# A change to a kernel

A Trainium2 kernel in raw Bass for eight cores. Each change is traced through the code before it is run; then its result is given, and at the end why.

## The inputs

From the reference program:

~~~python
D_MODEL = 1024
BATCH = 1
SEQ = 1024
DEPTH = 1
DEC_BATCH = 8
DEC_SEQ = 1
PAST_LEN = 1024
PAGE_SIZE = 128
HEAD_DIM = 64
W_MIX = D_MODEL
W_SB = W_MIX // 2
W_FOX = W_MIX - W_SB
H_SB = W_SB // HEAD_DIM
H_FOX = W_FOX // HEAD_DIM
N_HEADS = H_SB + H_FOX
D_FF = 4 * D_MODEL
N_META = 16
Q_BLOCK = 128
N_IN = 3 * W_SB + 3 * W_FOX + H_FOX
EPS = 1e-6
NEG = -1e30
FORGET_BIAS_INIT = 2.0
kernel_name = "hymba_stickbreaking_fox_decode_step"
_drawn_inputs = setup_inputs
def setup_inputs(seed: int = 0) -> dict:
    key = jax.random.key(seed)
    ks = jax.random.split(key, 24)
    n_pages = PAST_LEN // PAGE_SIZE
    n_used = DEC_BATCH * n_pages
    n_pool = n_used + (n_used + 3) // 4
    nrm = lambda k, shape, s=1.0: jax.random.normal(k, shape, jnp.float32) * s
    gain = lambda k, shape: 1.0 + nrm(k, shape, 0.05)
    page_table = jax.random.permutation(ks[5], n_pool)[:n_used].reshape(DEC_BATCH, n_pages).astype(jnp.int32)
    return {
        "x_prompt": nrm(ks[0], (BATCH, SEQ, D_MODEL)),
        "x_sample": nrm(ks[1], (DEC_BATCH, DEC_SEQ, D_MODEL)),
        "cache_k": nrm(ks[2], (DEPTH, n_pool, PAGE_SIZE, N_HEADS, HEAD_DIM)),
        "cache_v": nrm(ks[3], (DEPTH, n_pool, PAGE_SIZE, N_HEADS, HEAD_DIM)),
        "cache_logf": jax.nn.log_sigmoid(FORGET_BIAS_INIT + nrm(ks[4], (DEPTH, n_pool, PAGE_SIZE, H_FOX))),
        "page_table": page_table,
        "meta_tokens": nrm(ks[6], (N_META, D_MODEL)),
        "norm_attn": gain(ks[7], (DEPTH, D_MODEL)),
        "w_in": nrm(ks[8], (DEPTH, D_MODEL, N_IN), D_MODEL ** -0.5),
        "b_forget": FORGET_BIAS_INIT + nrm(ks[9], (DEPTH, H_FOX), 0.5),
        "q_norm": gain(ks[10], (DEPTH, HEAD_DIM)),
        "k_norm": gain(ks[11], (DEPTH, HEAD_DIM)),
        "out_norm_sb": gain(ks[12], (DEPTH, W_SB)),
        "out_norm_fox": gain(ks[13], (DEPTH, W_FOX)),
        "w_out": nrm(ks[14], (DEPTH, W_MIX, D_MODEL), W_MIX ** -0.5),
        "norm_mlp": gain(ks[15], (DEPTH, D_MODEL)),
        "w_up": nrm(ks[16], (DEPTH, D_MODEL, D_FF), D_MODEL ** -0.5),
        "w_down": nrm(ks[17], (DEPTH, D_FF, D_MODEL), D_FF ** -0.5),
    }
def setup_inputs(seed=0):
    import zlib
    import numpy as np
    out = dict(_drawn_inputs(seed))
    spreads = {}
    factors = {}
    for name, (base, spread) in spreads.items():
        noise = np.random.default_rng([zlib.crc32(name.encode()), seed]).standard_normal(out[name].shape)
        drawn = base * np.exp(spread * noise) if base else spread * noise
        out[name] = __import__('jax').numpy.asarray(drawn.astype(out[name].dtype))
    for name, factor in factors.items():
        out[name] = (out[name] * factor).astype(out[name].dtype)
    return out
~~~

## The kernel

This version passes the check below. Parts that the changes do not touch are left out, as marked.

~~~python
from contextlib import ExitStack
import numpy as np
import concourse.bass as bass
import concourse.mybir as mybir
from concourse.alu_op_type import AluOpType as ALU
F32 = mybir.dt.float32
F32R = mybir.dt.float32r
BF16 = mybir.dt.bfloat16
I32 = mybir.dt.int32
ACT = mybir.ActivationFunctionType
AX = mybir.AxisListType
CORES = 8
P = 128
D = 1024
KT = D // P
SEQ, META = 1024, 16
TP = META + SEQ
SAMPLE = TP
T = TP + 2
OWN = SEQ // CORES
NQ = OWN + 1
HD = 64
NH, H_FOX = 16, 8
PAIRS = NH // 2
SB_PAIRS = PAIRS // 2
GROUPS = 4
GW = D // GROUPS
NBLK = 9
PAGES, PAGE = 8, 128
FF = 4 * D
FT = FF // P
EPS = 1e-6
SCALE = HD ** -0.5
NEG = -1e30
BIG = float(2.0 ** 60)
CHUNKS = [(0, 348), (348, 696), (696, T)]
THIRD = 348
TZ = 3 * THIRD
RAW = 4
LATE = 16
RING = 4
CACHE = 6
LAST = 13
TILE = 32
TILES = P // TILE
Z_BANK, TURN_BANKS, OUT_BANK, JOB_BANKS = 0, (3, 7), 4, (5, 6)
WARM_BANK = 5
FRONT_BANKS = (0, 1, 2, 3, 4, 7)
FRONT_BLOCKS, ARRIVING = len(FRONT_BANKS), 5
GATED = GW + H_FOX
HALF = 4 * GATED
SUM_COL = GATED + 8
WARM_UP = 8
def first_query(block):
    return max(0, OWN - (P // CORES) * (block + 1))
TURN_FROM = first_query(3)
def key_jobs(p):
    return [("K", p, ci) for ci in range(len(CHUNKS))]
def norm_jobs(p):
    return [("N", p, ci) for ci in range(len(CHUNKS))]
def value_jobs(g, a, b):
    return [("V", g, blk) for blk in range(a, b)]
def out_jobs(*tiles):
    return [("O", i) for i in tiles]
FILL = {
# ... lines 66 to 83 left out
BEFORE_SCORES = {12: norm_jobs(7), 13: out_jobs(2)}
BEFORE_VALUES = {13: [("dec_shift",)] + out_jobs(3), 14: [("dec_pages", 1)], 15: out_jobs(7)}
JOBS = [(n, job) for n in sorted(FILL) for job in FILL[n] + BEFORE_SCORES.get(n, []) + BEFORE_VALUES.get(n, [])]
JOB = {job: i for i, (_, job) in enumerate(JOBS)}
BY_ACT = ("own_sum", "V", "q_sum", "N", "spread", "o_sum")
def emptied(job):
    act = job[0] in BY_ACT
    return sum((o[0] in BY_ACT) == act for _, o in JOBS[:JOB[job] + 1])
FIRST = [("x", 0), ("V", 0, 0), ("x", 1), ("x", 2), ("x", 3), ("V", 0, 1)] + [("x", k) for k in range(4, KT)]
STREAM = ([("q", 0), ("K", 0), ("q", 1), ("K", 1), ("q", 2),
# ... lines 94 to 96 left out
PLACE = {item: i for i, item in enumerate(STREAM)}
N_OUT = KT
LAG = 2
LATE_ORDER = [at for j in range(FT + LAG) for at in (("up", j), ("down", j - LAG)) if 0 <= at[1] < FT]
WEIGHTS = [item for item in STREAM if item[0] in "VKq"]
SPLITS = [("V", 0, 0), ("V", 0, 1)] + [s for s in STREAM if s[0] in "KV"]
SPLIT_AT = {-1: [("V", 0, 0), ("V", 0, 1), ("K", 0), ("K", 1)], 0: [("V", 1, 0), ("V", 1, 1)], 1: [("K", 2)], 3: [("K", 3)],
            4: [("V", 2, 0), ("V", 2, 1)], 5: [("K", 4)], 7: [("K", 5)], 8: [("V", 3, 0), ("V", 3, 1)], 9: [("K", 6)],
            11: [("K", 7)]}
EARLY_SPLITS = (3, 7)
assert [s for n in sorted(SPLIT_AT) for s in SPLIT_AT[n]] == SPLITS
SQUARES = 3
ACT_FRONT = [("hi", 0), ("square", 0), ("V", 0, 0), ("hi", 1), ("square", 1), ("hi", 2), ("square", 2), ("hi", 3), ("V", 0, 1),
             ("square", 3), ("hi", 4), ("square", 4), ("hi", 5), ("square", 5), ("hi", 6), ("hi", 7), ("square", 6), ("square", 7)]
DVE_FRONT = [("lo", 0), ("V", 0, 0), ("lo", 1), ("add", 1), ("lo", 2), ("add", 2), ("lo", 3), ("V", 0, 1), ("lo", 4), ("add", 3),
             ("lo", 5), ("add", 4), ("lo", 6), ("lo", 7), ("add", 5), ("add", 6), ("add", 7)]
def value_width(g):
    return GW if g else GATED
def split_place(b, item):
    at = item[2] * HALF if item[0] == "V" else 2 * HALF
    width = 4 * value_width(item[1]) if item[0] == "V" else D
    return slice(at, at + width)
def value_weights(b, g, k):
    at = k // 4 * HALF + k % 4 * value_width(g)
    return [b[n][:, at:at + value_width(g)] for n in ("w_hi", "w_lo")]
def split_source(b, item):
    if item[:2] == ("V", 0):
        return b["cache"][:, :, :].rearrange("p s n -> p (s n)")[:, item[2] * HALF:(item[2] + 1) * HALF]
    return b["raw"][:, PLACE[item] % RAW, 0:D]
def split_arrived(eng, s, item):
    if item[:2] == ("V", 0):
        eng.wait_ge(s["v0_in"][item[2]], 16)
    else:
        raw_ready(eng, s, PLACE[item])
def x_tile(b, k):
    if k < RAW:
        return b["raw"][:, k, :]
    return b["v"][:, :, :, :].rearrange("p g j n -> p (g j n)")[:, (k - RAW) * T:(k - RAW + 1) * T]
def second(b):
    return b["turned"][:, 1, :, :].rearrange("p j t -> p (j t)")[:, 0:T]
def square_of(b, k):
    if k % SQUARES == 2:
        return b["rstd"][:, :]
    if not k:
        return b["norm"][:, 0:T]
    return second(b) if k % SQUARES else b["w"][:, 0:T]
def split_count(item):
    return SPLITS.index(item) + 1
def split_before(item):
    if item[0] == "V":
        return JOB[("V", item[1] - 1, NBLK - 1)] + 1 if item[1] else 0
    return JOB[("K", item[1] - 1, len(CHUNKS) - 1)] + 1 if item[1] else 0
UNITS = [(which, half, page) for half in range(2) for which in "kv" for page in range(PAGES)]
KEY_PAGES_AT = {1: (0, [0, 1]), 2: (0, [2, 3]), 3: (0, [4]), 4: (0, [5]), 5: (0, [6, 7]), 10: (1, [0, 1]), 11: (1, [2, 3, 4]), 12: (1, [5, 6, 7])}
GATHERED_AT = {4: [("v", 0, 2), ("v", 0, 3)], 5: [("v", 0, 4)], 6: [("v", 0, 5), ("v", 0, 0)], 7: [("v", 0, 1), ("v", 0, 6), ("v", 0, 7)],
# ... lines 152 to 154 left out
def unit_slot(u):
    return u % CACHE if u < PAGES else u % PAGES
def unit_arrived(unit):
    u = UNITS.index(unit)
    return unit_slot(u), 16 * sum(unit_slot(o) == unit_slot(u) for o in range(u + 1))
def cache_slot(b, slot):
    if slot < CACHE:
        return b["cache"][:, slot, :]
    return b["a"][:, (slot - CACHE) * (D // 2):(slot - CACHE + 1) * (D // 2)]
def f(ap):
    return ap.bitcast(F32)
def bias_place(b, n):
    if n in (LAST, LAST + 2):
        return b["v"][:, 0, :, :].rearrange("p j n -> p (j n)")[:, 0:TZ]
    return b["decay"][:, :]
def page_logs(b):
    return b["o"][0:PAGES, :, :].rearrange("p k t -> p (k t)")[:, 0:PAGE * H_FOX]
def flat(ap):
    return ap.rearrange("p a b -> p (a b)")
class Memory:
    def __init__(self, nc, stack):
        self.nc, self.stack = nc, stack
    def buf(self, name, *shape, dtype=F32):
        return self.stack.enter_context(self.nc.sbuf_tensor("sb_" + name, [P, *shape], dtype))
    def sem(self, name):
        return self.stack.enter_context(self.nc.semaphore(name))
    def sems(self, name, n):
        return [self.sem(f"{name}{i}") for i in range(n)]
def decoder(nc, d):
    with ExitStack() as keep:
        m = Memory(nc, keep)
        ps = keep.enter_context(nc.psum_tensor("ps", [P, 8, 512], F32))
# ... lines 187 to 192 left out
                  v_out=m.sems("v_out", 2))
# ... lines 194 to 201 left out
def attention_phase(nc, d, b, s, m):
    b |= dict(
        w_hi=m.buf("w_hi", 2 * HALF + D, dtype=F32R), w_lo=m.buf("w_lo", 2 * HALF + D, dtype=F32R),
# ... lines 205 to 211 left out
        identb=m.buf("identb", P, dtype=BF16), gate_tok=m.buf("gate_tok", NBLK, H_FOX),
        rcol=m.buf("rcol", NBLK), rown=m.buf("rown", NQ), own_sq=m.buf("own_sq", NQ), q_sq=m.buf("q_sq", 2, NQ),
        qk_gain=m.buf("qk_gain", 2), bias=m.buf("bias", 1), lf_new=m.buf("lf_new", 1), own_col=m.buf("own_col", 1),
        page=m.buf("page", PAGES, dtype=I32), page_f=m.buf("page_f", PAGES), part_i=m.buf("part_i", 2, dtype=I32), page_id=m.buf("page_id", 1, dtype=I32),
        part=m.buf("part", 1), rows_f=m.buf("rows_f", 3, PAGES), rows=m.buf("rows", 2, PAGES, dtype=I32),
        lfp=m.buf("lfp", PAGES, H_FOX), mx=m.buf("mx", 2), nmx=m.buf("nmx", 2), den=m.buf("den", 2), rden=m.buf("rden", 2),
        dec_s=m.buf("dec_s", 2, PAGES, H_FOX), dec_sp=m.buf("dec_sp", PAGES, H_FOX), dec_t=m.buf("dec_t", PAGES + 1, H_FOX),
        dec_own=m.buf("dec_own", SB_PAIRS), dec_mx=m.buf("dec_mx", H_FOX), dec_m8=m.buf("dec_m8", 1),
        dec_m=m.buf("dec_m", H_FOX), after=m.buf("after", 2, PAGES, H_FOX), dec_den=m.buf("dec_den", 2, H_FOX), dec_rden=m.buf("dec_rden", H_FOX), new_w=m.buf("new_w", H_FOX), own_head=m.buf("own_head", H_FOX))
    b |= dict(o_sq=b["q"][:, 0:SB_PAIRS, :], on=b["q"][:, 0:SB_PAIRS, :])
    names = ("ones built filled copied x_sq x_hi x_lo summed gate_tok gate_proj h_own own_sq own_sum col_sums sums "
             "rstd rcol rown gate_biased gate_exp gate_cap gate_log gate decay_sum "
             "rows_out bias_in biased w_hi w_lo job act_empty dve_empty z e_done capped l_done softplus scanned x_done p_done "
             "mx nmx p_raw rden turn turn_act turn_dve pv o_moved q_sq q_norm q_done k_sq k_norm k_done ks_hi ks_lo "
             "qs_hi qs_lo own_in front_v front_moved ramp masks o_sq2 o_part o_root on "
             "rows cache_prod after dec_k dec_exp dec_cap dec_log "
             "dec_sp dec_w own_prod dec_mx dec_e dec_part dec_m dec_scaled dec_rden new_w on_fox").split()
    s |= {n: m.sem(n) for n in names}
    constants(nc, d, b, s)
    with nc.Block() as block:
        heads_sync(block, d, b, s)
        heads_pool(block, d, b, s)
        heads_scalar(block, b, s)
        heads_vector(block, b, s)
        heads_tensor(block, b, s)
def load_raw(sp, d, b, s, i):
    slot = i % RAW
    if STREAM[i][0] == "W":
        sp.dma_start(b["raw"][:, slot, 0:D], d["w_late"][STREAM[i][1]]).then_inc(s["raw_in"][slot], 16)
    else:
        sp.dma_start(b["raw"][:, slot, 0:D], d["w_first"][WEIGHTS.index(STREAM[i])]).then_inc(s["raw_in"][slot], 16)
def raw_ready(eng, s, i):
    eng.wait_ge(s["raw_in"][i % RAW], 16 * (i // RAW + 2))
def x_landed(s, k):
    return s["raw_in"][k] if k < RAW else s["x_in"][k - RAW]
def load_first(sp, d, b, s, item):
    if item[0] == "x":
        sp.dma_start(x_tile(b, item[1]), d["x_all"][item[1]]).then_inc(x_landed(s, item[1]), 16)
    else:
        sp.dma_start(split_source(b, item), d["w_v0"][item[2]]).then_inc(s["v0_in"][item[2]], 16)
N_LOADS, N_EARLY = 4, 3
def front_buffers(b):
    return b["a"][:, 0:KT * NQ], b["turned"][:, 0, :, :].rearrange("p j t -> p (j t)")[:, 0:TP], b["k"][:, 0:TP]
def warm_up(pe, b, times):
    for _ in range(times):
        pe.matmul(b["ps"][:, WARM_BANK, 0:P], b["ones"][:, :], b["ones"][:, :], start=True, stop=True)
def constants(nc, d, b, s):
    with nc.Block() as block:
        @block.sync
        def _(sp):
            sp.dma_start(b["gains"][:, :], d["gains"]).then_inc(s["first_loads"], 16)
            for item in FIRST[:N_EARLY]:
                load_first(sp, d, b, s, item)
        @block.gpsimd
        def _(pool):
            shapes = [(b["ident"][:, :], 0.0, 1, -1, ALU.not_equal, 1.0),
                      (b["ntri"][:, :], -1.0, 1, -1, ALU.is_ge, 0.0),
                      (b["later"][:, :], 1.0, 1, -1, ALU.is_gt, 0.0)]
            pool.iota(b["part_i"][:, 0:1], [[1, 1]], base=0, channel_multiplier=1).then_inc(s["built"], 1)
            for ap, start, _, _, _, _ in shapes:
                pool.memset(ap, start).then_inc(s["filled"], 1)
            pool.wait_ge(s["filled"], len(shapes))
            for ap, _, cm, step, op, fill in shapes:
                pool.affine_select(out=ap, in_=ap, compare_op=op, fill=fill, base=0, pattern=[[step, P]],
                                   channel_multiplier=cm).then_inc(s["built"], 1)
        @block.scalar
        def _(act):
            act.preload_act_table_set("natural_log_exp_and_others")
        @block.tensor
        def _(pe):
            pe.wait_ge(s["ones"], 1)
            warm_up(pe, b, WARM_UP)
        @block.vector
        def _(dve):
            dve.memset(b["ones"][:, :], 1.0).then_inc(s["ones"], 1)
            dve.memset(b["negones"][:, :], -1.0)
            dve.memset(b["one"][:, :], 1.0)
            dve.memset(b["eps"][:, :], EPS)
            dve.memset(b["blockones"][:, :], 0.0).then_inc(s["copied"], 1)
            dve.memset(b["decay"][:, TP:], NEG).then_inc(s["copied"], 1)
            dve.memset(b["own_head"][:, :], 0.0).then_inc(s["copied"], 1)
            dve.memset(b["norm"][:, T:], 0.0)
            dve.memset(f(b["ks"][:, :, T:]), 0.0)
            dve.wait_ge(s["copied"], 3)
            dve.memset(b["blockones"][0:HD, 0:HD], 1.0)
            dve.memset(b["blockones"][HD:P, HD:P], 1.0)
            dve.wait_ge(s["built"], 4)
            dve.tensor_copy(b["part"][:, :], b["part_i"][:, 0:1]).then_inc(s["copied"], 1)
            dve.tensor_copy(b["identb"][:, :], b["ident"][:, :])
            for tile in range(TILES):
                rows, at = slice(tile * TILE, (tile + 1) * TILE), tile * (TILE + H_FOX)
                dve.tensor_copy(b["own_head"][rows, :], b["ident"][rows, at:at + H_FOX])
def heads_sync(block, d, b, s):
    @block.sync
    def _(sp):
        for item in FIRST[N_EARLY:]:
            load_first(sp, d, b, s, item)
        sp.dma_start(b["page_id"][0:PAGES, :], d["pages"].rearrange("(p o) -> p o", o=1)).then_inc(s["id_in"], 16)
        sp.dma_start(b["page"][:, :], d["pages"].partition_broadcast(P)).then_inc(s["loads"], 16)
        sp.dma_start(b["own_col"][:, :], d["own_col"]).then_inc(s["loads"], 16)
        sp.dma_start(b["x_own"][:, :, :], d["x_own"]).then_inc(s["own_in"], 16)
        sp.dma_start(b["qk_gain"][:, :], d["qk_gain"]).then_inc(s["loads"], 16)
        sp.dma_start(b["bias"][0:H_FOX, :], d["b_forget"]).then_inc(s["loads"], 16)
        for i in range(len(STREAM)):
            before = STREAM[i - RAW] if i >= RAW else ("x", i)
            if before[0] == "x":
                sp.wait_ge(s["x_lo"], before[1] + 1)
                sp.wait_ge(s["x_sq"], before[1] + 1)
            elif before[0] == "q":
                sp.wait_ge(s["job"], JOB[before] + 1)
            elif before[0] == "W":
                sp.wait_ge(s["job"], JOB[("O", 2 * before[1] + 1)] + 1)
            else:
                sp.wait_ge(s["w_lo"], split_count(before))
            load_raw(sp, d, b, s, i)
            if STREAM[i] == ("W", RAW - 1):
                sp.wait_ge(s["job"], JOB[("K", PAIRS - 1, len(CHUNKS) - 1)] + 1)
            for late in range(*LATE_AT.get(STREAM[i], (0, 0))):
                load_late(sp, d, b, s, late)
LATE_AT = {("W", RAW - 1): (0, 6), ("W", 5): (6, 10), ("W", 6): (10, 12), ("W", 7): (12, LATE)}
def late_tile(b, i):
    return b["late"][:, i % LATE * D:(i % LATE + 1) * D]
def load_late(sp, d, b, s, i):
    sp.dma_start(late_tile(b, i), d["w_late"][N_OUT + i]).then_inc(s["late_in"][i % LATE], 16)
def heads_pool(block, d, b, s):
    @block.gpsimd
    def _(pool):
        def gather(u):
            which, half, page = UNITS[u]
            slot, _ = unit_arrived(UNITS[u])
            earlier = [o for o in range(u) if unit_slot(o) == slot]
            if half and which == "k":
                pool.wait_ge(s["job"], JOB[("dec_out", 0)] + 1)
            elif earlier:
                pool.wait_ge(s["dec_k"], half * PAGES + UNITS[earlier[-1]][2] + 1)
            elif slot >= CACHE:
                pool.wait_ge(s["scanned"], NH // 2)
            pool.indirect_dma_start(
                cache_slot(b, slot), None, d["cache_k" if which == "k" else "cache_v"],
                bass.IndirectOffsetOnAxis(ap=b["rows"][:, half, page:page + 1], axis=0)).then_inc(
                    s["cache_in"][slot], 16)
        def bias(n):
            place = bias_place(b, n)
            if n == NH // 2:
                pool.wait_ge(s["rows_out"], 16)
            elif n == LAST:
                pool.wait_ge(s["pv"], LAST - 1)
                pool.wait_ge(s["v_out"][0], 64)
                pool.memset(place[:, TP:], NEG)
            elif n == LAST + 1:
                pool.wait_ge(s["mx"], LAST - NH // 2)
            else:
                pool.wait_ge(s["mx"], n - NH // 2 - (n == LAST + 2))
            pool.dma_start(place[:, 0:TP], d["decay_rows"][n - NH // 2].partition_broadcast(P)).then_inc(s["bias_in"], 16)
            pool.wait_ge(s["bias_in"], 16 * (n - NH // 2 + 1))
            pool.tensor_tensor(place[:, 0:TP], place[:, 0:TP], b["mask_fox"][:, 0:TP], ALU.add).then_inc(s["biased"], 1)
        def keys_out(p):
            if p < SB_PAIRS:
                pool.wait_ge(s["dve_empty"], emptied(("K", p, 2)))
            else:
                pool.wait_ge(s["k_done"], p - SB_PAIRS + 1)
            pool.dma_start(d["k_out"][p], b["k"][:, 0:SAMPLE + 1]).then_inc(s["k_out"], 16)
        def values_out(g):
            pool.wait_ge(s["act_empty"], emptied(("V", g, NBLK - 1)))
            pool.dma_start(d["v_out"][g, 0:SEQ].rearrange("(j p) n -> p j n", p=P), b["v"][:, g % 2, 0:NBLK - 1, :]
                           ).then_inc(s["v_out"][g % 2], 16)
            pool.dma_start(d["v_out"][g, SEQ:], b["v"][0:META + 1, g % 2, NBLK - 1, :]).then_inc(s["v_out"][g % 2], 16)
        _, ramp, _ = front_buffers(b)
        pool.wait_ge(s["id_in"], 16)
        pool.indirect_dma_start(page_logs(b), None, d["cache_logf"],
                                bass.IndirectOffsetOnAxis(ap=b["page_id"][0:PAGES, :], axis=0)).then_inc(s["lf_in"], 16)
        pool.iota(ramp.bitcast(I32), [[1, TP]], base=0, channel_multiplier=0).then_inc(s["built"], 1)
        pool.wait_ge(s["w_lo"], split_count(("V", 0, 1)))
        pool.wait_ge(s["rows"], 1)
        for u in range(CACHE):
            gather(u)
        pool.wait_ge(s["gate"], 1)
        pool.dma_start(d["nl_out"], second(b)[0:H_FOX, 0:SAMPLE + 1]).then_inc(s["nl_out"], 16)
        pool.wait_ge(s["decay_sum"], 1)
        pool.dma_start(d["decay_rows"], b["decay"][0:H_FOX, 0:TP]).then_inc(s["rows_out"], 16)
        values_out(0)
        keys_out(0)
        for n in range(NH):
            if n == 2:
                bias(NH // 2)
            elif NH // 2 <= n < LAST:
                bias(n + 1)
            if n % 2 == 0 and n < 6:
                keys_out(n // 2 + 1)
            if n == 3:
                gather(CACHE)
                gather(CACHE + 1)
            for which, half, page in GATHERED_AT.get(n, ()):
                gather(UNITS.index((which, half, page)))
            if n % 2 == 1 and 7 <= n < 14:
                keys_out(n // 2 + 1)
            if n in (3, 7, 11):
                values_out(n // 4 + 1)
            if n in (12, 13):
                bias(n + 2)
        pool.wait_ge(s["nl_out"], 16)
        pool.wait_ge(s["k_out"], 16 * PAIRS)
        for i in range(2):
            pool.wait_ge(s["v_out"][i], 32 * GROUPS // 2)
def thirds(x):
    return x[:, 0:TZ].rearrange("p (c n) -> p c n", n=THIRD)
def row_sums(psf):
    return psf[:, 0:T]
def column_sums(ps):
    return ps[:, FRONT_BANKS[0], SUM_COL:SUM_COL + NBLK]
def front_values(ps, blk):
    return ps[:, FRONT_BANKS[blk], 0:GATED]
def heads_scalar(block, b, s):
    ps, psf = b["ps"], b["psf"]
    gain, eps, one = b["gains"], b["eps"], b["one"]
    own_sq, _, _ = front_buffers(b)
    @block.scalar
    def _(act):
        def split_high(item):
            split_arrived(act, s, item)
            if split_before(item):
                act.wait_ge(s["job"], split_before(item))
            act.activation(b["w_hi"][:, split_place(b, item)], split_source(b, item), ACT.Copy).then_inc(s["w_hi"], 1)
        def gate_columns(blk, rows, bank):
            act.activation(b["gate_tok"][0:rows, blk, :], bank[0:rows, GW:GATED], ACT.Copy, scale=b["rcol"][0:rows, blk:blk + 1])
        def empty(job):
# ... lines 438 to 441 left out
            if kind == "own_sum":
                act.activation(b["rown"][:, :], bank[:, 0:NQ], ACT.Ln, scale=1.0 / D, bias=eps[:, :]
                               ).then_inc(s["act_empty"], 1)
                act.wait_ge(s["act_empty"], emptied(job))
                act.activation(b["rown"][:, :], b["rown"][:, :], ACT.Exp, scale=-0.5).then_inc(s["rown"], 1)
            elif kind == "V":
                _, g, blk = job
                rows = P if blk < NBLK - 1 else T - SEQ
                if blk == 0 and g >= 2:
                    act.wait_ge(s["pv"], 4 * (g - 1))
                    act.wait_ge(s["v_out"][g % 2], 32 * (g // 2))
                if not g:
                    gate_columns(blk, rows, bank)
                act.activation(b["v"][0:rows, g % 2, blk, :], bank[0:rows, 0:GW], ACT.Copy,
                               scale=b["rcol"][0:rows, blk:blk + 1]).then_inc(s["act_empty"], 1)
            elif kind == "q_sum":
                act.activation(flat(b["q_sq"][:, :, :]), bank[:, 0:2 * NQ], ACT.Ln, scale=1.0 / HD, bias=eps[:, :]
                               ).then_inc(s["act_empty"], 1)
            elif kind == "N":
                t0, t1 = CHUNKS[job[2]]
                act.activation(b["norm"][:, t0:t1], bank[:, 0:t1 - t0], ACT.Ln, scale=1.0 / HD, bias=eps[:, :]
                               ).then_inc(s["act_empty"], 1)
            elif kind == "o_sum":
                act.activation(b["o_root"][:, :], bank[:, 0:NQ], ACT.Ln, scale=2.0 / D, bias=eps[:, :]
                               ).then_inc(s["act_empty"], 1)
                act.wait_ge(s["act_empty"], emptied(job))
                act.activation(b["o_root"][:, :], b["o_root"][:, :], ACT.Exp, scale=-0.5).then_inc(s["o_root"], 1)
            elif kind == "spread":
                if job[1]:
                    act.wait_ge(s["dec_k"], PAGES)
                act.activation(b["q_spread"][:, :], bank, ACT.Copy).then_inc(s["act_empty"], 1)
        def queries_high(p, h):
            at, other = slice(h * HD, (h + 1) * HD), slice((1 - h) * HD, (2 - h) * HD)
            act.activation(b["qs"][at, h, 0, :], b["q"][at, p, 0:OWN], ACT.Copy).then_inc(s["qs_hi"], 1)
            act.activation(b["qs"][other, h, 0, :], b["q"][at, p, 0:OWN], ACT.Copy).then_inc(s["qs_hi"], 1)
        def own_keys_high(p, h):
            at = slice(h * HD, (h + 1) * HD)
            if h == 0:
                keys_ready(p)
            act.activation(b["ks"][at, h, 0:T], b["k"][at, :], ACT.Copy).then_inc(s["ks_hi"], 1)
        def keys_high(p, h):
            queries_high(p, h)
            own_keys_high(p, h)
        def root_keys(p):
            act.wait_ge(s["act_empty"], emptied(("N", p, len(CHUNKS) - 1)))
            act.activation(b["norm"][:, 0:T], b["norm"][:, 0:T], ACT.Exp, scale=-0.5).then_inc(s["k_norm"], 1)
        def weights_of(n):
            h = n % 2
            act.wait_ge(s["z"], n + 1)
            act.wait_ge(s["nmx"], n - 7)
            act.activation(b["w"][:, 0:TP], b["w"][:, 0:TP], ACT.Exp, bias=b["nmx"][:, h:h + 1],
                           accum_out=b["den"][:, h:h + 1]).then_inc(s["p_raw"], 1)
        def turned_low(n):
            if n == 1:
                act.wait_ge(s["nl_out"], 16)
            if n > 1:
                act.wait_ge(s["pv"], n // 2 * 2)
            act.wait_ge(s["turn"], 3 * n + 1)
            act.activation(b["turned"][:, n % 2, 0:4, TURN_FROM:], ps[:, TURN_BANKS[0], :].rearrange("p (j t) -> p j t", j=4)[:, :, TURN_FROM:],
                           ACT.Copy).then_inc(s["turn_act"], 1)
        def turned_tail(n):
            act.wait_ge(s["turn"], 3 * n + 3)
            act.activation(b["turned"][0:META, n % 2, NBLK - 1, :], ps[0:META, TURN_BANKS[0], 0:P], ACT.Copy
                           ).then_inc(s["turn_act"], 1)
        def out_moved(p):
            act.wait_ge(s["pv"], 2 * p + 2)
            act.activation(b["o"][:, p, 0:OWN], ps[:, OUT_BANK, 0:OWN], ACT.Copy).then_inc(s["o_moved"], 1)
        def queries_ready(p):
            if p >= SB_PAIRS:
                act.wait_ge(s["q_done"], (p - SB_PAIRS) // 2 + 1)
            else:
                act.wait_ge(s["dve_empty"], emptied(("q", p)))
        def keys_ready(p):
            if p >= SB_PAIRS:
                act.wait_ge(s["k_done"], p - SB_PAIRS + 1)
            else:
                act.wait_ge(s["dve_empty"], emptied(("K", p, 2)))
        def front_empty(blk):
            if blk >= ARRIVING:
                gate_columns(blk, P, front_values(ps, blk))
            act.activation(b["v"][:, 0, blk, :], front_values(ps, blk)[:, 0:GW], ACT.Copy, scale=b["rcol"][:, blk:blk + 1]
                           ).then_inc(s["front_moved"], 1)
# ... lines 524 to 539 left out
        act.wait_ge(s["col_sums"], 1)
        act.activation(b["rcol"][:, :], column_sums(ps), ACT.Ln, scale=1.0 / D, bias=eps[:, :]).then_inc(s["rcol"], 1)
        act.wait_ge(s["rcol"], 1)
        act.activation(b["rcol"][:, :], b["rcol"][:, :], ACT.Exp, scale=-0.5).then_inc(s["rcol"], 1)
# ... lines 544 to 555 left out
        act.wait_ge(s["sums"], 1)
        act.activation(b["rstd"][:, :], row_sums(psf), ACT.Ln, scale=1.0 / D, bias=eps[:, :]).then_inc(s["rstd"], 1)
        act.wait_ge(s["rstd"], 1)
        act.activation(b["rstd"][:, :], b["rstd"][:, :], ACT.Exp, scale=-0.5).then_inc(s["rstd"], 1)
# ... lines 560 to 563 left out
        act.activation(b["a"][0:H_FOX, 0:T], ps[0:H_FOX, 0:3, :].rearrange("p b n -> p (b n)")[:, 0:T], ACT.Identity,
                       bias=b["bias"][0:H_FOX, :]).then_inc(s["gate_biased"], 1)
        act.wait_ge(s["gate_biased"], 1)
        act.activation(b["w"][0:H_FOX, 0:T], b["a"][0:H_FOX, 0:T], ACT.Exp, scale=-1.0).then_inc(s["gate_exp"], 1)
        act.wait_ge(s["gate_cap"], 1)
        act.activation(b["w"][0:H_FOX, 0:T], b["w"][0:H_FOX, 0:T], ACT.Ln, bias=one[0:H_FOX, :]).then_inc(s["gate_log"], 1)
        queries_ready(0)
        keys_high(0, 0)
        split_high(SPLIT_AT[-1][3])
        keys_high(0, 1)
        for n in range(LAST):
# ... lines 575 to 577 left out
            if not fox:
                act.wait_ge(s["z"], n + 1)
                if n == 0:
                    act.wait_ge(s["gate"], 1)
                act.activation(thirds(b["a"]), ps[:, 0:3, 0:THIRD], ACT.Exp).then_inc(s["e_done"], 1)
                act.wait_ge(s["capped"], n + 1)
                act.activation(b["a"][:, 0:TZ], b["a"][:, 0:TZ], ACT.Ln, bias=one[:, :]).then_inc(s["l_done"], 1)
                for job in mine[:min(first, 1)]:
                    empty(job)
                for item in SPLIT_AT.get(n, ()) if n in EARLY_SPLITS else ():
                    split_high(item)
                for job in mine[1:first]:
                    empty(job)
                act.wait_ge(s["x_done"], n + 1)
                act.activation(b["w"][:, 0:TP], b["w"][:, 0:TP], ACT.Exp).then_inc(s["p_done"], 1)
            else:
                weights_of(n)
            if n == 8:
                act.wait_ge(s["dve_empty"], emptied(("dec_stick",)))
                act.activation(b["dec_s"][:, 0], b["dec_s"][:, 0], ACT.Exp).then_inc(s["dec_w"], 1)
            if n == 6:
                act.wait_ge(s["dec_k"], PAGES)
                act.activation(b["dec_sp"][:, :, :], b["dec_s"][:, 0], ACT.Exp).then_inc(s["dec_exp"], 1)
                act.wait_ge(s["dec_cap"], 1)
                act.activation(b["dec_sp"][:, :, :], b["dec_sp"][:, :, :], ACT.Ln, bias=one[:, :]).then_inc(s["dec_log"], 1)
            later, splits = mine[first:], () if n in EARLY_SPLITS else SPLIT_AT.get(n, ())
            new_keys = n % 2 == 1 and p + 1 < PAIRS
            if new_keys and p + 1 >= SB_PAIRS:
                last_norm = ("N", p + 1, len(CHUNKS) - 1)
                before = later.index(last_norm) + 1 if last_norm in later else 0
# ... lines 608 to 624 left out
            if n in (2, 4):
                g = n // 2 - 1
                act.wait_ge(s["dve_empty"], emptied(("q", 5 + 2 * g)))
                if g:
                    act.wait_ge(s["q_done"], 1)
                act.activation(b["q_sq"][:, :, :], b["q"][:, SB_PAIRS + 2 * g:SB_PAIRS + 2 * g + 2, :], ACT.Square
                               ).then_inc(s["q_sq"], 1)
            if n % 2 == 0 and SB_PAIRS <= p + 1 < PAIRS:
                act.wait_ge(s["dve_empty"], emptied(("K", p + 1, 2)))
                if p + 1 > SB_PAIRS:
                    act.wait_ge(s["k_done"], p + 1 - SB_PAIRS)
# ... lines 636 to 642 left out
            if n in (3, 5):
                act.wait_ge(s["act_empty"], emptied(("q_sum", n // 2 - 1)))
                act.activation(flat(b["q_sq"][:, :, :]), flat(b["q_sq"][:, :, :]), ACT.Exp, scale=-0.5
                               ).then_inc(s["q_norm"], 1)
            if n % 2:
                out_moved(p)
            if n == 9:
                act.wait_ge(s["dve_empty"], emptied(("dec_out", 0)))
                act.wait_ge(s["o_moved"], SB_PAIRS)
                act.activation(b["o_sq"][:, :, :], b["o"][:, 0:SB_PAIRS, :], ACT.Square).then_inc(s["o_sq2"], 1)
        queries_ready(7)
        queries_high(7, 0)
        weights_of(13)
        own_keys_high(7, 0)
        keys_high(7, 1)
        turned_low(13)
        turned_tail(13)
        weights_of(14)
        act.wait_ge(s["dve_empty"], emptied(("dec_shift",)))
        act.activation(b["dec_t"][:, :, :], b["dec_t"][:, :, :], ACT.Exp).then_inc(s["dec_e"], 1)
        out_moved(6)
        turned_low(14)
        turned_tail(14)
        weights_of(15)
        turned_low(15)
        turned_tail(15)
        out_moved(7)
def page_sums(b, half):
    return b["q_spread"][:, :] if half else cache_slot(b, 0)
def heads_vector(block, b, s):
    ps, psf = b["ps"], b["psf"]
    gain = b["gains"]
    own_sq, ramp_i, ramp = front_buffers(b)
    @block.vector
    def _(dve):
        def split_low(item):
            dve.wait_ge(s["w_hi"], split_count(item))
            dve.tensor_tensor(b["w_lo"][:, split_place(b, item)], split_source(b, item), f(b["w_hi"][:, split_place(b, item)]),
                              ALU.subtract).then_inc(s["w_lo"], 1)
        def empty(job):
            i = JOB[job]
# ... lines 684 to 745 left out
        def keys_low(p, h):
            at, other = slice(h * HD, (h + 1) * HD), slice((1 - h) * HD, (2 - h) * HD)
            dve.wait_ge(s["qs_hi"], 4 * p + 2 * h + 2)
            for out in (at, other):
                dve.tensor_tensor(b["qs"][out, h, 1, :], b["q"][at, p, 0:OWN], f(b["qs"][at, h, 0, :]), ALU.subtract
                                  ).then_inc(s["qs_lo"], 1)
            dve.wait_ge(s["ks_hi"], 2 * p + h + 1)
            dve.tensor_tensor(b["ks"][other, h, 0:T], b["k"][at, :], f(b["ks"][at, h, 0:T]), ALU.subtract).then_inc(s["ks_lo"], 1)
        def later_pages(x, which):
            sums = b["after"][:, which]
            dve.memset(sums[:, PAGES - 1, :], 0.0).then_inc(s["after"], 1)
            for page in range(PAGES - 2, -1, -1):
                dve.wait_ge(s["after"], which * PAGES + PAGES - 1 - page)
                dve.tensor_tensor(sums[:, page, :], sums[:, page + 1, :], x[:, page + 1, :], ALU.add).then_inc(s["after"], 1)
# ... lines 760 to 791 left out
        dve.memset(b["mask_fox"][:, TP:], NEG)
        dve.tensor_scalar(b["mask_sb"][:, 0:TP], ramp, b["own_col"][:, :], NEG, ALU.is_le, ALU.mult).then_inc(s["masks"], 1)
        dve.tensor_scalar(b["mask_fox"][:, 0:TP], ramp, b["own_col"][:, :], NEG, ALU.is_lt, ALU.mult).then_inc(s["masks"], 1)
        dve.wait_ge(s["own_sq"], 1)
        dve.tensor_reduce(b["own_sq"][:, :], own_sq.rearrange("p (k t) -> p t k", t=NQ), AX.X, ALU.add).then_inc(s["own_sum"], 1)
# ... lines 797 to 827 left out
        def last_keys():
            k, i = b["k"][:, :], SB_PAIRS - 1
            dve.wait_ge(s["k_norm"], i + 1)
            dve.scalar_tensor_tensor(k, k, b["qk_gain"][:, 1:2], b["norm"][:, 0:T], ALU.mult, ALU.mult
                                     ).then_inc(s["k_done"], 1)
            dve.wait_ge(s["k_done"], i + 1)
            dve.tensor_tensor(b["dec_own"][:, i:i + 1], k[:, SAMPLE:SAMPLE + 1], b["q"][:, PAIRS - 1, OWN:NQ], ALU.mult
                              ).then_inc(s["own_prod"], 1)
        def largest(n):
            h = n % 2
            dve.wait_ge(s["z"], n + 1)
            dve.wait_ge(s["turn"], 3 * n)
            dve.wait_ge(s["biased"], n - 7)
            dve.tensor_tensor_reduce(thirds(b["w"]), ps[:, 0:3, 0:THIRD], thirds(bias_place(b, n)), 1.0, NEG, ALU.add, ALU.max,
                                     b["mx"][:, h:h + 1]).then_inc(s["mx"], 1)
            dve.wait_ge(s["mx"], n - 7)
            dve.tensor_scalar(b["nmx"][:, h:h + 1], b["mx"][:, h:h + 1], -1.0, None, ALU.mult).then_inc(s["nmx"], 1)
        def normalise(n):
            h, w = n % 2, b["w"][:, 0:TP]
            dve.wait_ge(s["p_raw"], n - 7)
            dve.reciprocal(b["rden"][:, h:h + 1], b["den"][:, h:h + 1]).then_inc(s["rden"], 1)
            dve.wait_ge(s["rden"], n - 7)
            dve.tensor_scalar(w, w, b["rden"][:, h:h + 1], None, ALU.mult).then_inc(s["p_done"], 1)
        def turned_high(n):
            if n == 1:
                dve.wait_ge(s["nl_out"], 16)
            if n > 1:
                dve.wait_ge(s["pv"], n // 2 * 2)
            dve.wait_ge(s["turn"], 3 * n + 2)
            dve.tensor_copy(b["turned"][:, n % 2, 4:8, :], ps[:, TURN_BANKS[1], :].rearrange("p (j t) -> p j t", j=4)
                            ).then_inc(s["turn_dve"], 1)
        for n in range(LAST):
# ... lines 860 to 863 left out
            if not fox:
                dve.wait_ge(s["e_done"], n + 1)
                dve.tensor_scalar(sp_, sp_, BIG, None, ALU.min).then_inc(s["capped"], 1)
                if mine and mine[0][0] == "q":
                    empty(mine[0])
                    first = 1
                dve.wait_ge(s["l_done"], n + 1)
                dve.tensor_tensor(thirds(sp_), thirds(sp_), z, ALU.max).then_inc(s["softplus"], 1)
                if n:
                    dve.wait_ge(s["turn"], 3 * n)
                dve.wait_ge(s["softplus"], n + 1)
                dve.tensor_tensor_scan(w, sp_, sp_, 0.0, ALU.add, ALU.max).then_inc(s["scanned"], 1)
                if mine and mine[first][0] in ("q", "K"):
                    empty(mine[first])
                    first += 1
                dve.wait_ge(s["scanned"], n + 1)
                dve.tensor_tensor(thirds(w), z, thirds(w), ALU.subtract).then_inc(s["x_done"], 1)
# ... lines 881 to 938 left out
                    dve.scalar_tensor_tensor(b["on"][:, k, :], b["o"][:, k, :], gain[:, 2 * KT + k:2 * KT + k + 1],
                                             b["o_root"][:, :], ALU.mult, ALU.mult).then_inc(s["on"], 1)
# ... lines 941 to 983 left out
def three_passes(pe, out, hi, lo, start, stop):
    pe.matmul(out, hi[0], hi[1], start=start, stop=False, skip_group_check=True)
    pe.matmul(out, hi[0], lo[1], start=False, stop=False, skip_group_check=True)
    return pe.matmul(out, lo[0], hi[1], start=False, stop=stop, skip_group_check=True)
# ... lines 988 to 1167 left out
        def column_sums_of_squares():
            pe.wait_ge(s["summed"], KT - 1)
            for blk in range(NBLK):
                last = pe.matmul(column_sums(ps)[:, blk:blk + 1], b["norm"][:, blk * P:(blk + 1) * P], b["ones"][:, 0:1],
                                 start=False, stop=True, skip_group_check=True)
            last.then_inc(s["col_sums"], 1)
        def row_sums_of_squares():
            pe.wait_ge(s["front_moved"], 3)
            pe.wait_ge(s["gate_tok"], 1)
            for t0, t1 in [(0, 512), (512, 1024), (1024, T)]:
                last = pe.matmul(row_sums(psf)[:, t0:t1], b["ones"][:, :], b["norm"][:, t0:t1], start=True, stop=True,
                                 skip_group_check=True)
            last.then_inc(s["sums"], 1)
        def gate_turn():
            pe.wait_ge(s["rstd"], 1)
            pe.wait_ge(s["front_moved"], FRONT_BLOCKS)
            pe.wait_ge(s["act_empty"], emptied(("V", 0, NBLK - 1)))
            for blk in range(NBLK):
                rows = min(P, T - blk * P)
                last = pe.transpose(psf[0:H_FOX, blk * P:blk * P + rows], b["gate_tok"][0:rows, blk, :], b["ident"][0:rows, 0:rows])
            last.then_inc(s["gate_proj"], 1)
        warm_up(pe, b, WARM_UP + 6)
        def front_pass(k, tokens, weights, start, stop):
            for blk in range(FRONT_BLOCKS):
                last = pe.matmul(front_values(ps, blk), tokens[:, k, blk * P:(blk + 1) * P], weights, start=start, stop=stop,
                                 skip_group_check=True)
                if stop and blk in (ARRIVING - 1, FRONT_BLOCKS - 1):
                    last.then_inc(s["front_v"], 1)
# ... lines 1196 to 1212 left out
        for job in FILL[-1][5:]:
# ... lines 1214 to 1239 left out
PROJ_FIRST, PROJ_SECOND = (0, 1, 2), (3, 4)
def proj_place(ps, t):
    return ps[:, t // 3, t % 3 * NQ:(t % 3 + 1) * NQ]
def fox_out(pe, b, s, t, pairs):
    item = ("W", KT // 2 + t // 2)
    raw_ready(pe, s, PLACE[item])
    w = b["raw"][:, PLACE[item] % RAW, 0:D].rearrange("p (t k n) -> p t k n", t=2, k=SB_PAIRS)
    for k in pairs:
        last = pe.matmul(proj_place(b["ps"], t), w[:, t % 2, k, :], b["o"][:, k, :], start=(t % 3 == 0 and k == 0),
                         stop=(k == SB_PAIRS - 1), skip_group_check=True)
    return last
def mlp_phase(nc, d, b, s, m):
# ... lines 1252 to 1265 left out
    DOWN_BANKS, TOKEN_BANKS, NEW_BANKS, UP_BANKS = (4, 5), (6, 7), (0, 1), (3, 0, 1, 2)
    PROJ_GROUPS = [(0, 3), (3, 6), (6, 8)]
    def rooted(g):
        return 2 * g + 1
    def added(g):
        return 2 * g + 2
    def scaled(k):
        return k + 1
    def up_bank(j):
        return ps[:, UP_BANKS[j % 4], 0:NQ]
    def relu(j):
        return 3 * j + 1
    def squared(j):
        return 3 * j + 2
    def u_high(j):
        return 3 * j + 3
    def u_low(j):
        return 3 * j + 3 if j + 1 < FT else 3 * j + 2
    def weighed(j):
        return u_low(j) + 1
    def tile(kind, j):
        return late_tile(b, LATE_ORDER.index((kind, j)))
    def ready(eng, kind, j):
        i = LATE_ORDER.index((kind, j))
        eng.wait_ge(s["late_in"][i % LATE], 16 * (i // LATE + 1))
# ... lines 1291 to 1308 left out
            def down_high(j):
                ready(act, "down", j)
                if j >= RING:
                    act.wait_ge(down, j - RING + 1)
                act.activation(d_hi[:, j % RING, :], tile("down", j), ACT.Copy).then_inc(d_high, 1)
# ... lines 1314 to 1352 left out
            def down_low(j):
                dve.wait_ge(d_high, j + 1)
                dve.tensor_tensor(d_lo[:, j % RING, :], tile("down", j), f(d_hi[:, j % RING, :]), ALU.subtract).then_inc(low, 1)
# ... lines 1356 to 1402 left out
            def up_tile(j):
                ready(pe, "up", j)
                if j < 4:
                    pe.wait_ge(x_made, rooted(len(PROJ_GROUPS) - 1))
                else:
                    pe.wait_ge(u_made, relu(j - 4))
                for k in range(KT):
                    if j == 0:
                        pe.wait_ge(x_read, scaled(k))
                    last = pe.matmul(up_bank(j), tile("up", j)[:, k * P:(k + 1) * P], h2[:, k, :], start=(k == 0),
                                     stop=(k == KT - 1))
                last.then_inc(up, 1)
            def down_tile(j):
                pe.wait_ge(low, u_low(j))
                for uu, ww in ((u_hi, d_hi), (u_hi, d_lo), (u_lo, d_hi)):
                    for i, part_of in enumerate(halves):
                        last = pe.matmul(ps[:, DOWN_BANKS[i], :], uu[:, j % RING, :], ww[:, j % RING, part_of],
                                         start=(j == 0 and uu is u_hi and ww is d_hi), stop=(j == FT - 1 and uu is u_lo),
                                         skip_group_check=True)
                last.then_inc(down, 1)
            def token_sums():
                pe.wait_ge(x_part, 1)
                pe.wait_ge(o_root, 1)
                pe.matmul(ps[:, 7, 0:1], sum1[:, 0:OWN], b["ones"][:, 0:1], start=True, stop=True, skip_group_check=True)
                pe.matmul(ps[:, 7, 1:2], sum1[:, OWN:NQ].broadcast_to([P, P]), b["ones"][:, 0:1], start=False, stop=True,
                          skip_group_check=True).then_inc(x_sum, 1)
            def turn_rows(first):
                pe.wait_ge(x_root, 1)
                if not first:
                    pe.wait_ge(turn_moved, 2)
                for k in range(KT):
                    bank, at = TOKEN_BANKS[k // 4], slice(k % 4 * P, (k % 4 + 1) * P)
                    columns = x1[:, k, 0:OWN] if first else x1[:, k, OWN:NQ]
                    last = pe.transpose(ps[0:(P if first else 1), bank, at], columns, b["ident"][:, :])
                last.then_inc(turned, 1)
# ... lines 1438 to 1450 left out
def build(nc, n_pool):
    inputs = dict(
        x_all=[KT, P, T], x_own=[P, KT, NQ], w_first=[len(WEIGHTS), P, D], w_late=[N_OUT + len(LATE_ORDER), P, D],
        w_v0=[2, P, HALF], gains=[P, 3 * KT], qk_gain=[P, 2], b_forget=[H_FOX, 1], own_col=[P, 1],
        cache_k=[n_pool * PAGE * 2, D // 2], cache_v=[n_pool * PAGE * 2, D // 2], cache_logf=[n_pool, PAGE * H_FOX])
    outputs = dict(y_out=[NQ, D], k_out=[PAIRS, P, SAMPLE + 1], v_out=[GROUPS, SAMPLE + 1, GW], nl_out=[H_FOX, SAMPLE + 1])
    d = {n: nc.dram_tensor(n, shape, F32, kind="ExternalInput").ap() for n, shape in inputs.items()}
    d["pages"] = nc.dram_tensor("pages", [PAGES], I32, kind="ExternalInput").ap()
    d |= {n: nc.dram_tensor(n, shape, F32, kind="ExternalOutput").ap() for n, shape in outputs.items()}
    d["decay_rows"] = nc.dram_tensor("decay_rows", [H_FOX, TP], F32, kind="Internal").ap()
    decoder(nc, d)
def kernel(x_prompt, x_sample, cache_k, cache_v, cache_logf, page_table, meta_tokens, norm_attn, w_in, b_forget, q_norm,
# ... lines 1463 to 1469 left out
    def tiles(w):
        r, c = w.shape
        return w.reshape(r // P, P, c // P, P).transpose(2, 1, 0, 3).reshape(c // P, P, r)
# ... lines 1473 to 1484 left out
    qk_gain = arr(np.stack([np.tile(np.asarray(g)[0], 2) for g in (q_norm, k_norm)], axis=1))
# ... lines 1486 to 1519 left out
~~~

## The check

Each version is built for the chip and then run in the instruction-level simulator with its race detector on. The run must end, and the outputs must be finite and agree with the reference within bounds. A version can fail by a data race, a semaphore race, a deadlock, NaN or inf, wrong values, a read of memory that it has not written, or a refusal by the build. The simulator fills memory that was never written with NaN and refuses most reads of bytes that still belong to an earlier tile.

## Change 1, to the kernel above

~~~diff
--- before.py
+++ after.py
@@ -221,7 +221,7 @@
     b |= dict(o_sq=b["q"][:, 0:SB_PAIRS, :], on=b["q"][:, 0:SB_PAIRS, :])
     names = ("ones built filled copied x_sq x_hi x_lo summed gate_tok gate_proj h_own own_sq own_sum col_sums sums "
              "rstd rcol rown gate_biased gate_exp gate_cap gate_log gate decay_sum "
-             "rows_out bias_in biased w_hi w_lo job act_empty dve_empty z e_done capped l_done softplus scanned x_done p_done "
+             "rows_out first_bias bias_in biased w_hi w_lo job act_empty dve_empty z e_done capped l_done softplus scanned x_done p_done "
              "mx nmx p_raw rden turn turn_act turn_dve pv o_moved q_sq q_norm q_done k_sq k_norm k_done ks_hi ks_lo "
              "qs_hi qs_lo own_in front_v front_moved ramp masks o_sq2 o_part o_root on "
              "rows cache_prod after dec_k dec_exp dec_cap dec_log "
@@ -231,7 +231,7 @@
     with nc.Block() as block:
         heads_sync(block, d, b, s)
         heads_pool(block, d, b, s)
-        heads_scalar(block, b, s)
+        heads_scalar(block, d, b, s)
         heads_vector(block, b, s)
         heads_tensor(block, b, s)
 def load_raw(sp, d, b, s, i):
@@ -350,20 +350,16 @@
                 cache_slot(b, slot), None, d["cache_k" if which == "k" else "cache_v"],
                 bass.IndirectOffsetOnAxis(ap=b["rows"][:, half, page:page + 1], axis=0)).then_inc(
                     s["cache_in"][slot], 16)
-        def bias(n):
+        def add_mask(n):
             place = bias_place(b, n)
-            if n == NH // 2:
-                pool.wait_ge(s["rows_out"], 16)
-            elif n == LAST:
+            if n == LAST:
                 pool.wait_ge(s["pv"], LAST - 1)
                 pool.wait_ge(s["v_out"][0], 64)
                 pool.memset(place[:, TP:], NEG)
-            elif n == LAST + 1:
-                pool.wait_ge(s["mx"], LAST - NH // 2)
+            if n > NH // 2:
+                pool.wait_ge(s["bias_in"], 16 * (n - NH // 2))
             else:
-                pool.wait_ge(s["mx"], n - NH // 2 - (n == LAST + 2))
-            pool.dma_start(place[:, 0:TP], d["decay_rows"][n - NH // 2].partition_broadcast(P)).then_inc(s["bias_in"], 16)
-            pool.wait_ge(s["bias_in"], 16 * (n - NH // 2 + 1))
+                pool.wait_ge(s["first_bias"], 16)
             pool.tensor_tensor(place[:, 0:TP], place[:, 0:TP], b["mask_fox"][:, 0:TP], ALU.add).then_inc(s["biased"], 1)
         def keys_out(p):
             if p < SB_PAIRS:
@@ -393,9 +389,11 @@
         keys_out(0)
         for n in range(NH):
             if n == 2:
-                bias(NH // 2)
-            elif NH // 2 <= n < LAST:
-                bias(n + 1)
+                pool.wait_ge(s["rows_out"], 16)
+                pool.dma_start(bias_place(b, NH // 2)[:, 0:TP], d["decay_rows"][0].partition_broadcast(P)).then_inc(s["first_bias"], 16)
+                add_mask(NH // 2)
+            elif n in (8, 9):
+                add_mask(n + 1)
             if n % 2 == 0 and n < 6:
                 keys_out(n // 2 + 1)
             if n == 3:
@@ -407,8 +405,10 @@
                 keys_out(n // 2 + 1)
             if n in (3, 7, 11):
                 values_out(n // 4 + 1)
+            if 10 <= n < LAST:
+                add_mask(n + 1)
             if n in (12, 13):
-                bias(n + 2)
+                add_mask(n + 2)
         pool.wait_ge(s["nl_out"], 16)
         pool.wait_ge(s["k_out"], 16 * PAIRS)
         for i in range(2):
@@ -421,7 +421,7 @@
     return ps[:, FRONT_BANKS[0], SUM_COL:SUM_COL + NBLK]
 def front_values(ps, blk):
     return ps[:, FRONT_BANKS[blk], 0:GATED]
-def heads_scalar(block, b, s):
+def heads_scalar(block, d, b, s):
     ps, psf = b["ps"], b["psf"]
     gain, eps, one = b["gains"], b["eps"], b["one"]
     own_sq, _, _ = front_buffers(b)
@@ -491,6 +491,11 @@
             act.wait_ge(s["nmx"], n - 7)
             act.activation(b["w"][:, 0:TP], b["w"][:, 0:TP], ACT.Exp, bias=b["nmx"][:, h:h + 1],
                            accum_out=b["den"][:, h:h + 1]).then_inc(s["p_raw"], 1)
+        def fetch_bias(n):
+            if n == LAST:
+                act.wait_ge(s["pv"], LAST - 1)
+                act.wait_ge(s["v_out"][0], 64)
+            act.dma_start(bias_place(b, n)[:, 0:TP], d["decay_rows"][n - NH // 2].partition_broadcast(P)).then_inc(s["bias_in"], 16)
         def turned_low(n):
             if n == 1:
                 act.wait_ge(s["nl_out"], 16)
@@ -592,6 +597,9 @@
                 act.activation(b["w"][:, 0:TP], b["w"][:, 0:TP], ACT.Exp).then_inc(s["p_done"], 1)
             else:
                 weights_of(n)
+                fetch_bias(n + 1)
+                if n == LAST - 1:
+                    fetch_bias(n + 2)
             if n == 8:
                 act.wait_ge(s["dve_empty"], emptied(("dec_stick",)))
                 act.activation(b["dec_s"][:, 0], b["dec_s"][:, 0], ACT.Exp).then_inc(s["dec_w"], 1)
@@ -653,6 +661,7 @@
         queries_ready(7)
         queries_high(7, 0)
         weights_of(13)
+        fetch_bias(15)
         own_keys_high(7, 0)
         keys_high(7, 1)
         turned_low(13)
~~~

### Trace

1. The hunks, in order.
 - `names`: adds the semaphore `first_bias`.
 - Block and signature: `heads_scalar` now takes `d`.
 - `bias(n)` becomes `add_mask(n)`. The DMA and the `rows_out` and `mx` waits are gone. It waits on `bias_in` at 16*(n-8), or on `first_bias` at 16 for n=8, then adds the mask in place.
 - Pool loop: the head-8 DMA is issued at n=2. `add_mask(9)` and `add_mask(10)` run at n=8 and 9. `add_mask(11..13)` move behind that trip's gathers, `keys_out` and `values_out`. `add_mask(14)` and `add_mask(15)` run at n=12 and 13.
 - Scalar queue: new `fetch_bias(n)` issues the row DMA into `decay` or the `v` region, with +16 on `bias_in`. It is called after `weights_of(n)` for n=8..12, twice at n=12, and once after `weights_of(13)`.

2. Names and operands. `d["decay_rows"]` is set in `build` before `decoder(nc, d)`, and `heads_scalar(block, d, b, s)` passes it in. `bias_place` is module level. The DMA is a plain fp32 DRAM to SBUF copy with no cast, which the Trainium skill's DMA page allows from the Activation queue. The copy covers `0:TP` = 1040 columns, and `place` has TZ = 1044. One extra semaphore is the only growth. This closes.

3. Is `decay_rows` written before the scalar queue reads it? Pool waits `rows_out` 16, then issues row 0 with `first_bias`. `add_mask(8)` waits that and raises `biased` to 1. `largest(8)` waits `biased` 1, then raises `mx` and `nmx` to 1. `weights_of(8)` waits `nmx` 1 and only then does `fetch_bias(9)` run. The chain is complete, for the mask reads too.

4. Does a fetch overwrite a bias still being read? `fetch_bias(9)` writes `decay` after `nmx` 1; `nmx` is computed after `mx` 1, which `largest(8)` raises once it has read `decay`. At n=9 the wait is `nmx` 2, before `fetch_bias(10)`. At n=12 it is `nmx` 5, so head 12 has been read before `fetch_bias(14)` writes `decay`. `fetch_bias(15)` writes the `v` place after `nmx` 6, so head 13 has been read. The waits removed from Pool are replaced by these.

5. Head 13 goes into `v[:, 0]`. `fetch_bias(13)` waits `pv` 12 and `v_out[0]` 64. The values of group 2 serve heads 8..11, so `pv` 12 covers their last read, and 64 is two groups of two DMAs at 16 each. Can the scalar queue stall there? `out_moved(5)` at n=11 already waits `pv` 12, and `values_out(2)` belongs to Pool trip 7. That closes. The Pool memset writes `TP:TZ`, disjoint from the DMA's `0:TP`, and Pool repeats both waits before it.

6. Pool order. `add_mask(11)`, `add_mask(12)` and `add_mask(13)` now follow gathers and outputs. Could Pool wait for something that itself needs that bias? `values_out(3)` at n=11 waits for the emptying of V group 3, and `add_mask(12)` sits behind it. The weights of group 3 are split at n=8, and group 3 serves heads 12..15. `FILL` and `GATHERED_AT` are partly left out, so the exact trips of those jobs and gathers cannot be read. No cycle appears in the printed lines.

7. Count `bias_in`. Fetches 9, 10, 11, 12, 13, 14, 15 bring full totals of 16, 32, 48, 64, 80, 96, 112. `add_mask(9)` waits 16*(9-8) = 16, `add_mask(13)` waits 80, `add_mask(14)` waits 96, `add_mask(15)` waits 112. The totals agree; no wait asks for too much.

8. Can a wait be met by a DMA other than the one meant? First trips: `fetch_bias(10)` follows `weights_of(9)`, which needs `nmx` 2, hence `biased` 2, hence `bias_in` 16. So fetch 9 has fully landed before fetch 10 starts. The same holds for 11, 12 and 13: for instance `fetch_bias(13)` needs `nmx` 5, hence `biased` 5, hence `bias_in` 64.

9. The trip n=12 differs. The lines are `fetch_bias(n + 1)` and then `if n == LAST - 1: fetch_bias(n + 2)`. LAST is 13, so the queue issues fetch 13 and fetch 14 back to back. Fetch 14 is not LAST, so `fetch_bias(14)` has no wait at all. With `bias_in` at 64, both DMAs are in flight and both raise it. Pool's `add_mask(13)` waits for 80. Ten increments from fetch 13 and six from fetch 14 also make 80.

10. Does sharing one issuing queue save it? The Trainium skill's page on DMA says completion is not FIFO per issuing engine: a DMA posts its +1 per engine as each finishes, and two DMAs in flight on one semaphore let the later one's early completions fill the earlier one's count. It asks for one semaphore per in-flight slot. Both are 128-partition destinations, and nothing between the two issues waits for the first. So the wait at 80 can pass while part of head 13's row is missing from the `v` place. The Pool add would then race with those DMA writes. The old code waited on each DMA's full count right after issuing it, so it never had two in flight.

11. A second occurrence. `fetch_bias(15)` follows `weights_of(13)`, which needs `nmx` 6, hence `biased` 6. That proves only `add_mask(13)` and `bias_in` 80. `add_mask(14)` may still be waiting for 96 while fetch 14 and fetch 15 are both in flight. The wait at 112 counts every increment and is safe.

12. Is `first_bias` subject to the same thing? It has one increment and one wait at 16. It also keeps Pool's DMA off the semaphore raised by the scalar queue. That closes.

13. Weighing. The overwrites of `decay` and `v` are ordered by `nmx`, `pv` and `v_out[0]`, and the source row by the `rows_out` chain. The unseen job placement leaves a small doubt about a stall. The fault found is the wait on `bias_in` at 80 with two unordered DMAs raising it, met at head 13, with the wait at 96 exposed after it. A stale add is its consequence, but the ambiguous count comes first. The forecast is a semaphore race on `bias_in`.

Verdict before the run: it fails with a semaphore race (chance of passing: 14 in 100).

### Result

The version failed with a semaphore race.

~~~text
SemaphoreRace: Pool (I-381) waits for semaphore $168 bias_in >= 80, which can be met by Activation (I-840) (incremented it to 80) and also by Activation (I-841) (incremented it to 96): on hardware the wait may pass after either.
~~~

## Trying a fix

Steps 9 to 11 found it: Pool's `bias_in >= 80` in `add_mask(13)` is meant for fetch 13, I-840, while I-841, fetch 14, is in flight too. The repair can order each later increment behind the earlier one: `fetch_bias(14)` waits 80 and `fetch_bias(15)` waits 96, curing both occurrences without another semaphore.

~~~diff
--- before.py
+++ after.py
@@ -496,4 +496,6 @@
                 act.wait_ge(s["pv"], LAST - 1)
                 act.wait_ge(s["v_out"][0], 64)
+            elif n > LAST:
+                act.wait_ge(s["bias_in"], 16 * (n - NH // 2 - 1))
             act.dma_start(bias_place(b, n)[:, 0:TP], d["decay_rows"][n - NH // 2].partition_broadcast(P)).then_inc(s["bias_in"], 16)
         def turned_low(n):
~~~

Fetch 14 now starts after `bias_in` holds 80 and fetch 15 after 96, so no later increment can help an earlier wait. The scalar waits depend only on DMAs already issued on that queue, so they add no cycle, and all totals stay as they were. The remaining risk is a fault hidden behind the race: the left-out gathers and V jobs ahead of `add_mask(11)` to `add_mask(13)` on Pool could stall. That doubt is small. Chance of passing: 83 in 100.

The patched version passed the check.

The run confirms that the two scalar waits remove the reported race and that the reordered Pool queue completes; the patched version was not run on a chip. The wait at 96 before fetch 15 mends the second place, but no run tested it alone. The patch cures the fault with more order than the data needs: fetches 13 and 14 fill different places, yet no longer overlap, and the scalar queue is held meanwhile.

## Why change 1 failed

The Trainium skill's DMA page asks for one semaphore for each slot in flight, because a later DMA's engine completions can fill an earlier DMA's count. DMAs may still share a semaphore where each wait counts all that may be in flight, or where every increment that a wait does not count is ordered after that wait or after the increments it counts. The old `bias(n)` waited for each DMA's full count right after issuing it, so only one DMA on `bias_in` was in flight at a time.

A chip could be harmed: a second DMA's early engine completions can fill the first one's count, so the mask could be added to a row not fully landed.

The trace in hindsight. The forecast before the first run was right. Steps 9 and 10 decided it. Step 11's second occurrence also holds by the code, though the message does not name it: without the patch, fetches 14 and 15 may overlap under Pool's wait for fetch 14. Step 6 rested on left-out lines of `FILL` and `GATHERED_AT`; the patched version keeps that Pool order and ran to the end, which settles the doubt about a stall. It keeps the overwrite order of steps 4 and 5 as well, and the check reported nothing there.

To carry over. When DMAs move to another queue and lose the wait that followed each one, check every place where two are issued without a wait between them, and whether a wait for the first one's count on their shared semaphore can be met by the second.
